# A change to a kernel

A Trainium2 kernel in Tile. Each change is traced through the code before it is run; then its result is given, and at the end why.

## The inputs

From the reference program:

~~~python
D_MODEL = 1024
BATCH = 1
SEQ = 256
DEPTH = 1
MLA_HEADS = 8
MLA_Q_LORA = 384
MLA_KV_LORA = 256
MLA_DN = 64
MLA_DR = 32
MLA_DV = 64
ROPE_THETA = 10000.0
Q_BLOCK = 128
SSM_HEADS = 16
SSM_HEAD_DIM = 64
SSM_D_INNER = SSM_HEADS * SSM_HEAD_DIM
SSM_GROUPS = 4
SSM_STATE = 64
SSM_CONV = 5
SSM_CHUNK = 128
SSM_CONV_DIM = SSM_D_INNER + 2 * SSM_GROUPS * SSM_STATE
CNV_CH = 512
CNV_WIDTH = 31
N_EXPERTS = 32
TOP_K = 4
D_FF = 1024
SWIGLU_LIMIT = 7.0
SWIGLU_ALPHA = 1.702
MOE_BLOCK = 128
DN_ALPHA = (2 * DEPTH) ** 0.25
DN_BETA = (8 * DEPTH) ** -0.25
IN_SIZES = (MLA_Q_LORA, MLA_KV_LORA, MLA_DR,
            SSM_D_INNER, SSM_CONV_DIM, 2 * SSM_HEADS,
            CNV_CH, CNV_CH,
            3 * D_MODEL)
N_IN = sum(IN_SIZES)
kernel_name = "hybrid_mla_ssd_conformer_moe_deepnorm"
~~~

The reference program's inputs, by name, type and shape:

~~~text
x: float32 [1, 256, 1024]
w_in: float32 [1, 1024, 7360]
b_in: float32 [1, 7360]
mla_q_norm: float32 [1, 384]
mla_kv_norm: float32 [1, 256]
mla_w_uq: float32 [1, 384, 768]
mla_w_ukv: float32 [1, 256, 1024]
w_br_attn: float32 [1, 512, 1024]
ssm_conv_w: float32 [1, 5, 1536]
ssm_conv_b: float32 [1, 1536]
ssm_dt_bias: float32 [1, 2, 16]
ssm_a_log: float32 [1, 2, 16]
ssm_d: float32 [1, 16]
ssm_norm: float32 [1, 1024]
w_br_ssm: float32 [1, 1024, 1024]
cnv_dw_w: float32 [1, 31, 512]
cnv_dw_b: float32 [1, 512]
cnv_ln_g: float32 [1, 512]
cnv_ln_b: float32 [1, 512]
w_br_conv: float32 [1, 512, 1024]
b_br_conv: float32 [1, 1024]
w_out: float32 [1, 1024, 1024]
ln1_g: float32 [1, 1024]
ln1_b: float32 [1, 1024]
router_w: float32 [1, 1024, 32]
router_b: float32 [1, 32]
moe_w_gate_up: float32 [1, 32, 1024, 2048]
moe_b_gate_up: float32 [1, 32, 2048]
moe_w_down: float32 [1, 32, 1024, 1024]
moe_b_down: float32 [1, 32, 1024]
ln2_g: float32 [1, 1024]
ln2_b: float32 [1, 1024]
~~~

## The kernel

This version passes the check below. Parts that the changes do not touch are left out, as marked.

~~~python
from contextlib import ExitStack
import numpy as np
import concourse.bass as bass
import concourse.tile as tile
from concourse import mybir
from concourse._compat import with_exitstack
F32 = mybir.dt.float32
F32R = mybir.dt.float32r
I32 = mybir.dt.int32
U32 = mybir.dt.uint32
AF = mybir.ActivationFunctionType
ALU = mybir.AluOpType
AX = mybir.AxisListType
PSUM = bass.MemoryType.PSUM
P = 128
D = 1024
S = 256
KT = D // P
# ... lines 19 to 22 left out
NE = 32
FF = 1024
CAP = 64
TINY = 32
TOP = CAP + TINY
# ... lines 28 to 30 left out
RSQRT_SEED = float(0x5F3759DF)
# ... lines 32 to 38 left out
MANUAL = {mybir.EngineType.PE}
# ... lines 40 to 54 left out
def _plan():
    blocks, phase = [], {}
    r = np.arange
    def proj(off):
        cols = off + r(P) if np.isscalar(off) else off
        for kt in range(KT):
# ... lines 61 to 106 left out
VEC = {}
# ... lines 108 to 118 left out
def _consts():
    cols = [[], []]
    n = [0, 0]
    def add(name, a, part=0):
        a = np.asarray(a, np.float32)
        CST[name] = (part, n[part], a.shape[1])
        n[part] += a.shape[1]
# ... lines 126 to 128 left out
    add("ones", np.ones((P, P)))
# ... lines 130 to 140 left out
    add("iota_s", np.broadcast_to(np.arange(1, P + 1), (P, P)))
    e, n_ = np.arange(2 * NE) // 2, np.arange(2 * NE) % 2
    add("sel", (((p[:, None] // NE) % 2) == n_) & (p[:, None] % NE == e))
    slot = np.stack([p % CAP, p % TINY, p % TINY + CAP, p + TOP, p + TOP + P], 1) + 1
    add("slot", slot)
# ... lines 146 to 148 left out
def tile_trunk(ctx, tc, xT_d, xn_d, wf_d, vec_d, row_d, rw_d, cst_d, cst2_d, rope_d, ln1_d, ln2_d,
               bgu_d, bdn_d, wgu_d, wdn_d, out_d):
    nc = tc.nc
    V, A, T, PO = nc.vector, nc.scalar, nc.tensor, nc.gpsimd
# ... lines 153 to 155 left out
    def mm(name, shape=None):
        return psp.tile(shape or [P, 512], F32, tag="mm", name=name, bufs=4)
    def sm(name, shape=None):
        return psp.tile(shape or [P, 512], F32, tag="sm", name=name, bufs=4)
    cst = [p0.tile(list(CONSTS.shape), F32, name="cst"), None]
    def C(name, a=0, b=None):
        i, o, w = CST[name]
        return cst[i][:, o + a:o + (w if b is None else b)]
    def W(name, i):
        o, _ = VEC[name]
# ... lines 166 to 170 left out
    def slot(n, name, shape, dt=F32):
        return rings[n].tile(shape, dt, tag=f"r{n}", name=name, bufs=1)
    def open_ring(name, lo, hi):
        pool = ctx.enter_context(tc.tile_pool(name=name, bufs=1, side="right", reuse_waits="tile"))
        rings.update({n: pool for n in range(lo, hi)})
    open_ring("ring", 0, NR[0])
    wps, frs, xhs, mix, early = [ExitStack() for _ in range(5)]
# ... lines 178 to 181 left out
    m0 = early.enter_context(tc.tile_pool(name="m0", bufs=1, side="right"))
    vec = wp.tile([P, NV], F32, name="vec")
    xraw = slot(0, "xraw", [P, KT, S])
    xh = fx.tile([P, KT, S], F32R, name="xh")
    xl = fx.tile([P, KT, S], F32R, name="xl")
# ... lines 187 to 190 left out
    def unit(u):
        if u not in units:
# ... lines 193 to 197 left out
            for a in range(0, UB, n):
                b = slice(a, a + n)
                A.copy(h[:, b], raw[:, b])
# ... lines 201 to 218 left out
    for q in range(4):
        sl = slice(2 * q, 2 * q + 2)
        nc.sync.dma_start(xraw[:, sl], xT_d[:, sl])
        A.copy(xh[:, sl], xraw[:, sl])
# ... lines 223 to 225 left out
    cst[1] = m1.tile(list(CONSTS2.shape), F32, name="cst2")
# ... lines 227 to 235 left out
    def acc3(ps, nk, mh, ml):
        for k in range(nk):
            wh, wl = nxt()
            T.matmul(ps, wh, mh(k), start=(k == 0), stop=False)
            T.matmul(ps, wh, ml(k), start=False, stop=False)
            T.matmul(ps, wl, mh(k), start=False, stop=(k == nk - 1))
    def rsqrt(r, v, t):
        V.tensor_scalar(r.bitcast(I32), v.bitcast(I32), -0.5, RSQRT_SEED, op0=ALU.mult, op1=ALU.add)
        for _ in range(3):
# ... lines 245 to 247 left out
    def proj(name):
        ps = mm(name, [P, S])
        acc3(ps, KT, lambda k: xh[:, k], lambda k: xl[:, k])
        return ps
    def split(dst_h, dst_l, src):
        A.copy(dst_h, src)
        last["dve"] = V.tensor_sub(dst_l, src, dst_h.bitcast(F32))
    nh = sum(VEC["clb"])
# ... lines 256 to 262 left out
    def tmp(name, shape=None, tag="t1", bufs=4, dt=F32, pool=None):
        return (pool or m1).tile(shape or [P, S], dt, tag=tag, name=name, bufs=bufs)
    ups, cpr = slot(5, "ups", [P, 4 * (S + 30) + 2 * S]), None
# ... lines 266 to 268 left out
    cbc = slot(6, "cbc", [P, 8, S])
# ... lines 270 to 274 left out
    xs = slot(7, "xs", [P, 8, S])
    sz = slot(8, "sz", [P, 8, S])
    vkt = slot(4, "vkt", [P, 6 * S])
    vt = vkt[:, 0:4 * S].rearrange("p (c n) -> p c n", c=2)
    krr, tab = vkt[:, 4 * S:5 * S], vkt[:, 5 * S:6 * S]
    qts = slot(2, "qts", [P, 4, 2, S])
    kts = slot(3, "kts", [P, 4, 2, S])
# ... lines 282 to 290 left out
    def colsum(name, t):
        ps = sm(name, [P, 2])
        for c in range(2):
            T.matmul(ps[:, c:c + 1], t[:, c * P:(c + 1) * P], C("ones", 0, 1), start=True, stop=True)
        return ps
    def fold(name, src):
        t = tmp(name)
        V.tensor_reduce(t, src.rearrange("p c n -> p n c"), axis=AX.X, op=ALU.add)
        return t
    def spread(name, col):
        ps = sm(name, [P, S])
        for c in range(2):
            T.matmul(ps[:, c * P:(c + 1) * P], col[:, c:c + 1].to_broadcast([P, P]), C("ident"),
                     start=True, stop=True)
        return ps
    def rstd(name, ps, n, eps):
        w = m1.tile([P, 3, 2], F32, tag="rst", name=name + "w", bufs=4)
        V.tensor_scalar(w[:, 0], ps, 1.0 / n, eps, op0=ALU.mult, op1=ALU.add)
        rsqrt(w[:, 1], w[:, 0], w[:, 2])
        return w[:, 1]
    def do_cnv(c):
        pa = proj(f"pa{c}")
        at = tmp(f"cav{c}")
        A.activation(at, pa, AF.Identity, bias=W("b_a", c), scale=1.0)
        yield
        pg = proj(f"pg{c}")
        th = tmp(f"cth{c}")
        A.activation(th, pg, AF.Tanh, bias=W("b_g", c), scale=0.5)
# ... lines 319 to 338 left out
        V.scalar_tensor_tensor(dst, th, 1.0, acc, op0=ALU.add, op1=ALU.mult)
    def do_dt(_):
        sc = m0
        pdt = sm("pdt", [P, 2, NE])
        for c in range(2):
            T.transpose(pdt[:, c], dts[0][64:96, c * P:(c + 1) * P], C("ident")[64:96, 64:96])
        dtb = row[:, 0:NE]
        dtr = sc.tile([P, 2, NE], F32, name="dtr")
        V.tensor_tensor(dtr, pdt, dtb.unsqueeze(1).to_broadcast([P, 2, NE]), op=ALU.add)
        ee = sc.tile([P, 2, NE], F32, name="ee")
        A.activation(ee, dtr, AF.Abs)
        A.activation(ee, ee, AF.Exp, scale=-1.0)
        sv = sc.tile([P, 2, NE], F32, name="sv")
# ... lines 352 to 354 left out
        zz = sc.tile([P, 2, NE], F32, name="zz")
        V.tensor_mul(zz, sv, sv)
        qq = sc.tile([P, 2, NE], F32, name="qq")
# ... lines 358 to 360 left out
        V.scalar_tensor_tensor(qq, qq, 1.0, sv, op0=ALU.add, op1=ALU.mult)
        V.tensor_scalar(dtr, dtr, 0.0, 0.5, op0=ALU.max, op1=ALU.mult)
        V.tensor_add(dtv, dtr, qq)
        V.tensor_scalar_mul(dtv, dtv, 2.0)
        na = sc.tile([P, NE], F32, name="na")
# ... lines 366 to 368 left out
        A.copy(selr, C("addm", 0, NE))
        yield
        r2s = []
        for c in range(2):
            pr = sm(f"pr{c}", [P, 2, 16])
            for dr in range(2):
                m = (("slf", "uf"), ("ub", "slb"))[dr][c]
                T.matmul(pr[:, dr], C(m), av[:, c, dr * 16:dr * 16 + 16], start=True, stop=True)
# ... lines 377 to 379 left out
            r2 = sc.tile([P, 2, NE], F32, name=f"r2{c}")
# ... lines 381 to 383 left out
        for c, r2 in enumerate(r2s):
            prt = sm(f"prT{c}", [64, P])
            T.transpose(prt, r2.rearrange("p a e -> p (a e)"), C("ident"))
            cs = slice(c * P, (c + 1) * P)
            A.copy(csT[:, cs], prt)
# ... lines 389 to 392 left out
    def do_kr(_):
# ... lines 394 to 399 left out
        pkk = sm("pkk", [P, S])
        T.matmul(pkk, C("addm")[0:64], kro[0:64], start=True, stop=True)
        A.copy(krr, pkk)
    def do_cqn(_):
        parts = ((0, 3, "qn"), (3, 2, "kvn"))
        sqs = slot(1, "csq", [P, 5, S])
        A.activation(sqs, cq, AF.Square)
        sums = [fold(f"c{lo}f", sqs[:, lo:lo + n]) for lo, n, _ in parts]
        yield
        ws = [rstd(f"c{lo}", colsum(f"c{lo}s", t), n * P, 1e-6) for (lo, n, _), t in zip(parts, sums)]
        yield
        rs = [spread(f"c{lo}r", w) for (lo, _, _), w in zip(parts, ws)]
        for (lo, n, gn), r in zip(parts, rs):
            for t in range(n):
                V.scalar_tensor_tensor(cq[:, lo + t], cq[:, lo + t], W(gn, t), r, op0=ALU.mult, op1=ALU.mult)
                split(cqh[:, lo + t], cql[:, lo + t], cq[:, lo + t])
    def do_z(t):
        pz = proj(f"pz{t}")
        th = tmp(f"zth{t}")
        A.activation(th, pz, AF.Tanh, bias=W("b_z", t), scale=0.5)
        zv = tmp(f"zv{t}")
        A.activation(zv, pz, AF.Identity, bias=W("b_z", t), scale=0.5)
        V.scalar_tensor_tensor(sz[:, t], th, 1.0, zv, op0=ALU.add, op1=ALU.mult)
    def do_v(_):
        pv = [mm(f"pv{c}") for c in range(2)]
# ... lines 425 to 432 left out
        for c in range(2):
            A.copy(vt[:, c], pv[c])
    def do_qk(j):
        for i in range(2):
            pq = mm(f"pq{j}{i}", [P, S])
            acc3(pq, 3, lambda k: cqh[:, k], lambda k: cql[:, k])
            n_, r_ = (slice(0, 64), slice(64, 128)) if i == 0 else (slice(64, 128), slice(0, 64))
            A.copy(qts[n_, j, i], pq[n_])
            V.tensor_mul(qts[r_, j, i], pq[r_], tab[r_])
            A.copy(kts[r_, j, i], krr[r_])
        pkn = mm(f"pkn{j}", [P, S])
        acc3(pkn, 2, lambda k: cqh[:, 3 + k], lambda k: cql[:, 3 + k])
        A.copy(kts[0:64, j, 0], pkn[0:64])
        A.copy(kts[64:128, j, 1], pkn[64:128])
    def do_att(j):
        qt, kt_ = qts[:, j], kts[:, j]
        if j == 0:
            att["pe"] = slot(0, "pe", [P, 4, 2, S])
            att["pt"] = slot(1, "pt", [P, 2, 2, 2, S])
        pes = []
        pscs = [mm(f"psc{j}{qb}", [P, 2, S]) for qb in range(2)]
# ... lines 454 to 471 left out
        for qb, pe in enumerate(pes):
            ptp = mm(f"ptp{j}{qb}", [P, 2, 2, P])
            for i in range(2):
                for kb in range(2):
                    T.transpose(ptp[:, i, kb], pe[:, i, kb * P:(kb + 1) * P], C("ident"))
            A.copy(pt_[:, :, :, qb * P:(qb + 1) * P], ptp)
        yield
        po = mm(f"po{j}", [P, S])
# ... lines 480 to 485 left out
    def do_mid(_):
        early.close()
        m2s.append(mix.enter_context(tc.tile_pool(name="m2", bufs=1, side="right", reuse_waits="tile")))
    def do_ssd(g):
        m2 = m2s[0]
        cb = tmp(f"cb{g}", [P, 6, P], tag="cb", bufs=1, pool=m2)
        gp_ = slice((g % 2) * 64, (g % 2) * 64 + 64)
        for s in range(2):
            pcb = sm(f"pcb{g}{s}", [P, S])
            T.matmul(pcb, bmat[gp_, g // 2, s * P:(s + 1) * P], cmat[gp_, g // 2], start=True, stop=True)
            dg = pcb[:, s * P:(s + 1) * P]
            V.tensor_mul(cb[:, s], dg, C("uf"))
            V.tensor_mul(cb[:, 2 + s], dg, C("ub"))
            A.copy(cb[:, 4 + s], pcb[:, (1 - s) * P:(2 - s) * P])
        xd = tmp(f"xd{g}", [P, 2, 2, 256], tag="xd", bufs=1, pool=m2)
        for c in range(2):
            ptx = sm(f"ptx{g}{c}", [P, 256])
            for i in range(2):
                T.transpose(ptx[:, i * P:(i + 1) * P], xs[:, 2 * g + i, c * P:(c + 1) * P], C("ident"))
# ... lines 505 to 510 left out
        for dr in range(2):
            yield
            src_c, far = dr, 1 - dr
            fs = slice(far * P, (far + 1) * P)
# ... lines 515 to 517 left out
            for hh in range(2):
                pb = sm(f"pcs{g}{dr}{hh}", [P, 2, S])
# ... lines 520 to 537 left out
        py = sm(f"py{g}", [P, 2, S])
        for pr_ in range(2):
            for n_, (dr, full) in enumerate(((0, True), (1, True), (0, False), (1, False))):
# ... lines 541 to 568 left out
    def do_conf(_):
# ... lines 570 to 576 left out
        V.tensor_tensor(cacc, cacc, rm.unsqueeze(1).to_broadcast([P, 4, S]), op=ALU.subtract)
# ... lines 578 to 584 left out
        V.tensor_tensor(cacc, cacc, r.unsqueeze(1).to_broadcast([P, 4, S]), op=ALU.mult)
# ... lines 586 to 592 left out
    def do_g(d):
        for key in ("gc", "ga", "gs"):
            pg = proj(f"pg_{key}{d}")
            th = fr.tile([P, S], F32, tag="gth", name=f"th_{key}{d}", bufs=3 * NAHEAD)
            A.activation(th, pg, AF.Tanh, bias=W("b_" + key, d), scale=0.5)
# ... lines 598 to 601 left out
    def do_br(d):
        yc = gths["gc", d]
        pc = sm(f"ybc{d}", [P, S])
        acc3(pc, 4, lambda k: cvh[:, k], lambda k: cvl[:, k])
        V.scalar_tensor_tensor(yc, pc, W("bbc", d), yc, op0=ALU.add, op1=ALU.mult)
        for key, hh, ll, n in (("ga", oth, otl, 4), ("gs", ssh, ssl, 8)):
            yield
            th = gths[key, d]
            pb = sm(f"yb_{key}{d}", [P, S])
# ... lines 611 to 623 left out
    def ring_tile(name, n=None):
# ... lines 625 to 627 left out
        return slot(SLOTS[n % NR[4]], f"ew{n}_{name}", [P, 2048])
    def do_pre(n):
        e, u = divmod(n, 12)
        assert n == nload[0]
        t = ring_tile(f"{e}_{u}")
# ... lines 633 to 638 left out
    def load(e, u, n=None):
        if (e, u) in pre:
            return pre.pop((e, u))
        t = ring_tile(f"{e}_{u}", n)
# ... lines 643 to 651 left out
    live = {}
# ... lines 653 to 658 left out
    with tc.manual_schedule(engines=MANUAL):
# ... lines 660 to 662 left out
    lnp = ctx.enter_context(tc.tile_pool(name="lnp", bufs=1, side="right"))
    rw = lnp.tile([P, KT, NE], F32, name="rw")
    bgu_t = lnp.tile([P, 1024], F32R, name="bgu_t")
    bdn_t = lnp.tile([P, 512], F32R, name="bdn_t")
    rcs = lnp.tile([P, 2, NE], F32, name="rcs")
    lnr = lnp.tile([16, P], F32, name="lnr")
    lgb = lnp.tile([P, 2, KT], F32, name="lgb")
    V.tensor_copy(lgb.rearrange("p i k -> p (i k)"), vec[:, VEC["lng"][0]:VEC["lng"][0] + 2 * KT])
# ... lines 671 to 680 left out
    def biases():
        for t_, d_, n in ((bgu_t, bgu_d, 1024), (bdn_t, bdn_d, 512)):
            b_ = wp.tile([P, UB, P], F32, tag="raw", name=f"bst{n}", bufs=3).rearrange("p b n -> p (b n)")[:, 0:n]
            nc.sync.dma_start(b_, d_)
            A.copy(t_, b_)
            V.tensor_sub(t_[64:128], b_[64:128], t_[64:128].bitcast(F32))
    def router_weights():
        w2 = fr.tile([P, S], F32, tag="gth", name="rwb", bufs=3 * NAHEAD).rearrange("p (k e) -> p k e", k=KT)
        V.tensor_tensor(w2, rw, lgb[:, 1].unsqueeze(2).to_broadcast([P, KT, NE]), op=ALU.mult)
        V.tensor_reduce(rcs[:, 1], w2.rearrange("p k e -> p e k"), axis=AX.X, op=ALU.add)
        V.tensor_tensor(rw, rw, lgb[:, 0].unsqueeze(2).to_broadcast([P, KT, NE]), op=ALU.mult)
        V.tensor_reduce(rcs[:, 0], rw.rearrange("p k e -> p e k"), axis=AX.X, op=ALU.add)
        ps = sm("prcs", [P, 2, NE])
        T.matmul(ps, C("ones"), rcs, start=True, stop=True)
        V.tensor_copy(rcs, ps)
# ... lines 696 to 698 left out
    with tc.manual_schedule(engines=MANUAL):
        for n_, (kind, i) in enumerate(ORDER[N_MIX + 1:], N_MIX + 1):
            advance(kind, i)
            if kind == "g" and all(k != "g" for k, _ in ORDER[n_ + 1:]):
# ... lines 703 to 713 left out
    pw = [[sm(f"pw{c}{n}") for n in range(2)] for c in range(2)]
    held = []
    def out(group, c, ns):
        for kk, wh, wl in group:
            for i, (st, mv) in enumerate(((mxh, wh), (mxh, wl), (mxl, wh))):
# ... lines 719 to 721 left out
    with tc.manual_schedule(engines=MANUAL):
# ... lines 723 to 727 left out
                        last["sp"] = nc.sync.dma_start(xn[:, c], xn_d[c * P:(c + 1) * P])
                    A.mul(xn[:, c], xn[:, c], DN_ALPHA)
            if k < 5:
                for c in range(2):
                    out(held, c, (0, 1))
                held = []
    def ln_steps(mv, st):
        r, v, t = mv[:, 3:4], mv[:, 1:2], mv[:, 2:3]
        steps = [lambda: V.bn_aggr(mv[:, 0:2], st), lambda: V.tensor_scalar_add(v, v, 1e-5),
                 lambda: V.tensor_scalar(r.bitcast(I32), v.bitcast(I32), -0.5, RSQRT_SEED,
                                         op0=ALU.mult, op1=ALU.add)]
        for _ in range(3):
            steps += [lambda: V.tensor_mul(t, r, v),
                      lambda: V.scalar_tensor_tensor(t, t, -0.5, r, op0=ALU.mult, op1=ALU.mult),
                      lambda: V.scalar_tensor_tensor(r, t, 1.5, r, op0=ALU.add, op1=ALU.mult)]
        return steps
    def zip_run(*lists):
        for i in range(max(map(len, lists))):
            for l in lists:
                if i < len(l):
                    l[i]()
    while extra:
        with tc.issue_after(last["sp"].ins):
            last["sp"] = extra.pop(0)()
    wps.close()
    open_ring("ring4", NR[3], NR[4])
    do_pre(NR[3])
    while extra:
        extra.pop(0)()
    mo = ctx.enter_context(tc.tile_pool(name="mo", bufs=1, reuse_waits="tile"))
    nh_, nl_ = [t.rearrange("p (c n) -> p c n", c=2) for t in hi_lo("n")]
    acc = xn
    x1t = [mo.tile([P, KT, P], F32, tag="xg", name=f"x1t{c}", bufs=2) for c in range(2)]
    raw = mo.tile([P, D], F32, name="rawx")
    xgx = raw.rearrange("p (k n) -> p k n", k=KT)
    blt = mo.tile([P, NE, 2], F32R, name="blt")
    Gm = [mo.tile([P, NE], F32, name=f"Gm{c}") for c in range(2)]
# ... lines 765 to 770 stand in the diff
    ch = chain.enter_context(tc.tile_pool(name="ch", bufs=1, reuse_waits="tile"))
    pl, prk = [None, None], [None, None]
    Pm = [ch.tile([P, NE], F32, name=f"Pm{c}") for c in range(2)]
    eq = [ch.tile([P, 4, NE], F32, name=f"eq{c}") for c in range(2)]
    v8 = [ch.tile([P, 8], F32, name=f"v8{c}") for c in range(2)]
    nrm = ch.tile([P, 2, D], F32, name="nrm")
    def residual(c, n):
        ns = slice(n * 512, (n + 1) * 512)
        V.scalar_tensor_tensor(xn[:, c, ns], pw[c][n], 0.5, xn[:, c, ns], op0=ALU.mult, op1=ALU.add)
    def bns(c, n):
        V.bn_stats(lnv[c][1][:, n], xn[:, c, n * 512:(n + 1) * 512])
    def ln_row(i):
        pb = bank(i, f"lnr{i}", [P, 4, P])
        for k in range(4):
            r = i * 4 + k
            T.matmul(pb[:, k], C("ident")[0:16, r:r + 1].to_broadcast([16, P]), lnr, start=True, stop=True)
        return pb.rearrange("p a b -> p (a b)")
    def turn(c):
        for hf in range(2):
            ptp = mm(f"x1tp{c}{hf}", [P, 4, P])
            for k in range(4):
                kk = hf * 4 + k
                T.transpose(ptp[:, k], xn[:, c, kk * P:(kk + 1) * P], C("ident"))
            A.copy(x1t[c][:, hf * 4:hf * 4 + 4], ptp)
    def raw_logits(c, ks=range(KT)):
        if pl[c] is None:
            pl[c] = sm(f"plg{c}", [P, NE])
        for k in ks:
            T.matmul(pl[c], x1t[c][:, k], rw[:, k], start=(k == 0), stop=(k == KT - 1))
    def norm(c):
        mv = lnv[c][0]
        V.scalar_tensor_tensor(mv[:, 4:5], mv[:, 0:1], -1.0, mv[:, 3:4], op0=ALU.mult, op1=ALU.mult)
        for dst in (nh_, nrm):
            A.activation(dst[:, c], xn[:, c], AF.Identity, bias=mv[:, 4:5], scale=mv[:, 3:4])
    def low(c, n, eng):
        h = slice(n * 512, (n + 1) * 512)
        eng.tensor_tensor(nl_[:, c, h], nrm[:, c, h], nh_[:, c, h].bitcast(F32), op=ALU.subtract)
    def choose(c):
# ... lines 809 to 812 left out
        return [
# ... lines 814 to 818 left out
            lambda: V.tensor_tensor(eq[c], C("iota_e").unsqueeze(1).to_broadcast([P, 4, NE]),
                                    f8[:, 0:4].unsqueeze(2).to_broadcast([P, 4, NE]), op=ALU.is_equal),
            lambda: V.tensor_reduce(Pm[c], eq[c].rearrange("p k e -> p e k"), axis=AX.X, op=ALU.add)]
    def ranks(c):
        if c == 0:
            prk[0] = sm("prk0", [P, NE])
        T.matmul(prk[c], C("uf"), Pm[c], start=(c == 0), stop=True)
        if c == 0:
            prk[1] = sm("prk1", [P, NE])
            T.matmul(prk[1], C("ones"), Pm[0], start=True, stop=False)
# ... lines 829 to 836 left out
        V.tensor_tensor(gq, eq[c], ge.unsqueeze(2).to_broadcast([P, 4, NE]), op=ALU.mult)
        V.tensor_reduce(Gm[c], gq.rearrange("p k e -> p e k"), axis=AX.X, op=ALU.add)
    def onehot(dst, c, e0):
        V.tensor_tensor(dst[:, c], C("iota_s", 0, CAP).unsqueeze(1).to_broadcast([P, 2, CAP]),
                        rank[c][:, e0:e0 + 2].unsqueeze(2).to_broadcast([P, 2, CAP]), op=ALU.is_equal)
    def gather(pg, c, oh, parts=(0, 1)):
        for i in parts:
            src = (nh_, nl_)[i]
            for hf in range(2):
                T.matmul(pg[hf], oh, src[:, c, hf * 512:(hf + 1) * 512],
                         start=(c == 0 and i == 0), stop=(c == 1 and i == 1))
    def xcopy(dst, src, k):
        if k % 2:
            V.tensor_scalar(dst, src, lgb[:, 0, k:k + 1], lgb[:, 1, k:k + 1], op0=ALU.mult, op1=ALU.add)
        else:
            A.activation(dst, src, AF.Identity, scale=lgb[:, 0, k:k + 1], bias=lgb[:, 1, k:k + 1])
    def spread_rows(dst, src, name):
        for hf in range(2):
            pT = sm(f"pgt{name}{hf}", [P, 4, P])
            for k in range(4):
                T.transpose(pT[:, k], src(4 * hf + k), C("ident"))
            for k in range(4):
                xcopy(dst[:, 4 * hf + k], pT[:, k], 4 * hf + k)
    def rowk(k):
        return raw[:, k * P:(k + 1) * P]
    def pair(oh, c):
        return oh[:, c].rearrange("p r s -> p (r s)")
    def bias_lhs(e):
        bl = mo.tile([P, 2, CAP], F32R, tag="bl", name=f"bl{e}", bufs=2)
        V.tensor_copy(bl, blt[:, e].bitcast(F32).unsqueeze(2).to_broadcast([P, 2, CAP]))
        return bl.rearrange("p a b -> p (a b)")
    PO.memset(rankT.bitcast(F32), 0.0)
    with tc.manual_schedule():
        def part(c, n):
            out(held, c, (n,))
        def stats(c, n):
            residual(c, n)
            bns(c, n)
        l0, l1 = [ln_steps(*lnv[c]) for c in range(2)]
        out(held[:2], 0, (0, 1))
        for n in range(2):
            out(held[2:], 0, (n,))
            stats(0, n)
        part(1, 0)
        zip_run(l0, [lambda: None] * 2 + [lambda: residual(1, 0), lambda: None, lambda: None, lambda: bns(1, 0)])
        turn(0)
        part(1, 1)
        raw_logits(0, range(0, 4))
        stats(1, 1)
        turn(1)
        norm(0)
        raw_logits(0, range(4, KT))
        zip_run(l1, [lambda: None] * 5 + choose(0))
        norm(1)
        for n in range(2):
            low(0, n, PO)
        low(1, 0, PO)
        raw_logits(1)
        xg0 = mo.tile([P, KT, P], F32, tag="xg", name="xg0", bufs=2)
        lnt = ch.tile([P, 2, D], F32, name="lnt")
        for i in range(2):
            nc.sync.dma_start(lnt[:, i], ln1_d[i].partition_broadcast(P))
        ranks(0)
        zip_run(choose(1), [lambda: None, lambda: V.tensor_mul(rank[0], Pm[0], prk[0]),
                            lambda: onehot(ohp[0], 0, 0)])
        pg = [mm(f"pgx0{hf}") for hf in range(2)]
        gather(pg, 0, pair(ohp[0], 0), (0,))
        ranks(1)
        gather(pg, 0, pair(ohp[0], 0), (1,))
        V.tensor_mul(rank[1], Pm[1], prk[1])
# ... lines 907 to 912 stand in the diff
        gather(pg, 1, pair(ohp[0], 1))
        A.copy(raw[:, 0:512], pg[0])
        V.tensor_copy(raw[:, 512:D], pg[1])
        A.copy(blt.rearrange("p e n -> p (e n)"), C("sel"))
        bl0 = bias_lhs(0)
        spread_rows(xg0, rowk, "0")
        prt = sm("prt", [NE, 2, P])
        for c in range(2):
            T.transpose(prt[:, c], rank[c], C("ident"))
        A.mul(lnt, lnt, DN_ALPHA)
        gates(0)
        gates(1)
        last["ch"] = V.tensor_copy(cmx[96:P], cmx[96:P])
        A.copy(rankT[0:NE], prt.rearrange("e c t -> e (c t)"))
        A.copy(idr, C("ident"))
        for c in range(2):
            PO.tensor_tensor(acc[:, c], nrm[:, c], lnt[:, 0], op=ALU.mult)
            PO.tensor_tensor(acc[:, c], acc[:, c], lnt[:, 1], op=ALU.add)
    chain.close()
    ex = ctx.enter_context(tc.tile_pool(name="ex", bufs=1, reuse_waits="tile"))
    psums.close()
    pse = ctx.enter_context(tc.tile_pool(name="pse", bufs=1, space=PSUM))
# ... lines 935 to 941 stand in the diff
        gv = ex.tile([P, 256], F32, tag="gv", name=f"gv{name}", bufs=2)
        V.tensor_scalar_min(gv, ps[:, 0:256], LIMIT)
        sg = ex.tile([P, 256], F32, tag="sg", name=f"sg{name}", bufs=2)
        A.activation(sg, gv, AF.Tanh, scale=0.5 * SIG_ALPHA)
        uv = ex.tile([P, 256], F32, tag="uv", name=f"uv{name}", bufs=2)
        V.tensor_scalar(uv, ps[:, 256:512], LIMIT, -LIMIT, op0=ALU.min, op1=ALU.max)
        V.scalar_tensor_tensor(gv, sg, 1.0, gv, op0=ALU.add, op1=ALU.mult)
        V.scalar_tensor_tensor(uv, uv, 1.0, gv, op0=ALU.add, op1=ALU.mult)
        return uv
    def turned(uv, name, pT=None):
        if pT is None:
            pT = sm(f"pT{name}", [P, 2, P])
        for j in range(2):
            T.transpose(pT[:, j], uv[:, j * P:(j + 1) * P], C("ident"))
        hT = ex.tile([P, 2, P], F32, tag="hT", name=f"hT{name}", bufs=4)
        A.activation(hT, pT, AF.Copy, scale=0.5)
        return hT
    def gate_slots(lhs, e, name):
        pgs = sm(f"pgs{name}", [P, 1])
        for c in range(2):
            l = lhs(c).bitcast(F32)
            n = l.shape[-1]
            for h in range(P // n):
                T.matmul(pgs[h * n:(h + 1) * n], l, Gm[c][:, e:e + 1], start=(c == 0), stop=(c == 1))
        gsl = ex.tile([P, 1], F32, tag="gsl", name=f"gsl{name}", bufs=2)
        V.tensor_copy(gsl, pgs)
        return gsl
# ... lines 969 to 975 stand in the diff
    def scatter(pos, c, sc, ys, start=True):
        for i, y in enumerate(ys):
            for n in range(2):
                r = slice(n * 64, (n + 1) * 64)
                T.matmul(pos[n], sc[r, c * P:(c + 1) * P], y[r], start=(start and i == 0), stop=(i == 1))
    def add(c, n, po):
        dst = acc[:, c, n * 512:(n + 1) * 512]
        V.tensor_add(dst, dst, po)
    def flush(prev):
        if prev:
            e, sc, yh, yl = prev
            for c in range(2):
                pos = [sm(f"pos{e}{c}{n}") for n in range(2)]
# ... lines 989 to 1079 stand in the diff
            V.tensor_scalar(oh[:, c], C("iota_s"), rank[c][:, e:e + 1], -float(TOP + part * P),
                            op0=ALU.subtract, op1=ALU.is_equal)
        return oh
    def heavy_gather(e, part, ohx):
        nm = f"{e}h{part}"
        pg = [sm(f"pgx{nm}{hf}") for hf in range(2)]
        for c in range(2):
            gather(pg, c, ohx[:, c])
        rows = []
        for i in range(4):
            r = ex.tile([P, 256], F32, tag=("gv", "uv")[i % 2], name=f"raw{nm}{i}", bufs=2)
            (V.tensor_copy if i % 2 else A.copy)(r, pg[i // 2][:, i % 2 * 256:(i % 2 + 1) * 256])
            rows.append(r)
        spread_rows(xgx, lambda k: rows[k // 2][:, k % 2 * P:(k % 2 + 1) * P], nm)
    def heavy(e, part, wt, cur):
        nm = f"{e}h{part}"
        ohx = heavy_onehot(e, part)
        heavy_gather(e, part, ohx)
        bls = [blt[:, e, n:n + 1].to_broadcast([P, P]) for n in range(2)]
        qs = [(h, q) for q in range(2) for h in range(2)]
        ps = {hq: bank(i, f"pGU{nm}{hq[0]}{hq[1]}") for i, hq in enumerate(qs)}
        for h, q in qs:
            T.matmul(ps[h, q], bls[h], bgu_t[:, q * 512:(q + 1) * 512], start=True, stop=False)
        for k in range(KT):
            for h, q in qs:
                T.matmul(ps[h, q].rearrange("p (g n) -> p g n", g=2), xgx[:, k], quarter(wt[k], h, q),
                         start=False, stop=(k == KT - 1))
        gsl = gate_slots(lambda c: ohx[:, c], e, nm)
        _, sc, yh, yl = cur
        scatter_lhs(e, 3 + part, sc, nm)
        hT = {hq: turned(swiglu(ps[hq], f"{nm}_{hq[0]}{hq[1]}"), f"{nm}_{hq[0]}{hq[1]}") for hq in qs}
        for n in range(2):
            pY = bank(n, f"pY{nm}{n}")
            T.matmul(pY, bls[n], bdn_t, start=True, stop=False)
            for b in range(2):
                for h in range(2):
                    for j in range(2):
                        T.matmul(pY, hT[h, b][:, j], wt[KT + 2 * b + h][:, j, n * 512:(n + 1) * 512],
                                 start=False, stop=(b == 1 and h == 1 and j == 1))
            weigh(pY, gsl, yh, yl)
            for c in range(2):
                po = sm(f"pos{nm}{c}{n}")
                for i, y in enumerate((yh, yl)):
                    T.matmul(po, sc[:, c * P:(c + 1) * P], y, start=(i == 0), stop=(i == 1))
                add(c, n, po)
    parked = (ex.tile([P, S], F32R, name="sc"), ex.tile([P, 512], F32R, name="yh"),
              ex.tile([P, 512], F32R, name="yl"))
    ENG = mybir.EngineType
    ALL = (ENG.PE, ENG.Activation, ENG.DVE, ENG.Pool, ENG.SP)
# ... lines 1129 to 1134 stand in the diff
        more = e // 2 + 1 < NE // 2
        if e % 2 == 0:
            oh, xg = ohn, xgn
            if more:
                ohn = mo.tile([P, 2, 2, CAP], F32R, tag="ohp", name=f"ohp{e + 2}", bufs=2)
                xgn = mo.tile([P, KT, P], F32, tag="xg", name=f"xg{e + 2}", bufs=2)
                with tc.issue_after(last["ch"].ins):
                    for c in range(2):
                        onehot(ohn, c, e + 2)
        def fill(arm, e=e, more=more):
            if more and e % 2 == 0:
                pg = [sm(f"pgx{e}{arm}{hf}") for hf in range(2)]
                for c in range(2):
                    gather(pg, c, pair(ohn, c))
                A.copy(raw[:, 0:512], pg[0])
                V.tensor_copy(raw[:, 512:D], pg[1])
            elif more:
                spread_rows(xgn, rowk, f"{e}{arm}")
        wt = [load(e, u) for u in range(12)]
        bl = nbl
        if e + 1 < NE:
            nbl = bias_lhs(e + 1)
        if e == NE - 1:
            flush(prev)
            prev = None
            free = [nload[0] + i for i in range(4)]
            with tc.If(count(NE, ALL) > TOP):
                for x in range(NE):
                    with tc.If(count(x, ALL) > TOP):
# ... lines 1164 to 1179 stand in the diff
        st2 = ex.tile([P, 2, 2, 6], F32, name="st2")
        _, sc, yh, yl = prev
# ... lines 1182 to 1188 stand in the diff
        def add1(n):
            dst = acc[:, 1, n * 512:(n + 1) * 512]
            V.tensor_add(dst, dst, pz[1][n])
            pz[1][n] = dst
        def bns2(c, n):
            V.bn_stats(st2[:, c, n], pz[c][n])
        def finish(c):
            yo, mv = acc[:, c], mv2[:, c]
            mean, rs = mv[:, 0:1], mv[:, 3:4]
            lo, hi = slice(0, 512), slice(512, D)
            def scaled(n, q):
                A.activation(yo[:, q], pz[c][n], AF.Identity, bias=mv[:, 4:5], scale=rs)
                V.tensor_tensor(yo[:, q], yo[:, q], lg[n], op=ALU.mult)
            def low1():
                if c:
                    V.scalar_tensor_tensor(yo[:, lo], yo[:, lo], mean, lg[0], op0=ALU.subtract, op1=ALU.mult)
                else:
                    scaled(0, lo)
            def high():
                scaled(1, hi)
                for i in range(2):
                    q = slice(512 + i * 256, 768 + i * 256)
                    PO.tensor_tensor(yo[:, q], yo[:, q], lb[i], op=ALU.add)
            def low2():
                if c:
                    V.scalar_tensor_tensor(yo[:, lo], yo[:, lo], rs, lg[2], op0=ALU.mult, op1=ALU.add)
                else:
                    V.tensor_tensor(yo[:, lo], yo[:, lo], lg[2], op=ALU.add)
            def store():
                for q in (lo, hi):
                    nc.sync.dma_start(out_d[c * P:(c + 1) * P, q], yo[:, q])
            return low1, high, low2, store
        total(0)
        total(1)
        lg = [ln_row(i) for i in range(4)]
        lb = [ex.tile([P, 256], F32, tag="hT", name=f"lb{i}", bufs=4) for i in range(2)]
        for i in range(2):
            A.copy(lb[i], lg[3][:, i * 256:(i + 1) * 256])
# ... lines 1227 to 1243 left out
def pack(inputs):
    f = {k: np.asarray(v) for k, v in inputs.items()}
    x = f["x"][0]
    src = {k: f[k][0] for k in ("w_in", "mla_w_uq", "mla_w_ukv", "w_br_attn", "w_br_ssm", "w_br_conv", "w_out")}
    wf = np.zeros((NU * UB, P, P), np.float32)
    for i, (name, k0, cols) in enumerate(BLOCKS):
        wf[i] = src[name][k0:k0 + P][:, cols]
# ... lines 1251 to 1281 left out
    kp = lambda a: a.reshape(KT, P, -1).transpose(1, 0, 2)
# ... lines 1283 to 1292 left out
def kernel(**inputs):
# ... lines 1294 to 1298 left out
    for name in _INS:
        a = packed[name]
        arrays[f"in_{name}_dram"] = a
        args.append(nc.dram_tensor(f"in_{name}_dram", a.shape, mybir.dt.from_np(a.dtype), kind="ExternalInput").ap())
# ... lines 1303 to 1307 left out
~~~

## The check

Each version is built for the chip and then run in the instruction-level simulator with its race detector on. The run must end, and the outputs must be finite and agree with the reference within bounds. A version can fail by a data race, a semaphore race, a deadlock, NaN or inf, wrong values, a read of memory that it has not written, or a refusal by the build. The simulator fills memory that was never written with NaN and refuses most reads of bytes that still belong to an earlier tile. Tile gives a tile its slot at its first write; tiles of one tag take their slots in the order in which the code first writes them, while other ready work may be reordered; a deadlock over slots is found when the kernel is built. The race detector takes semaphore waits and drains, with what follows from them, as order. Queue order serves between TensorE's matmuls and transposes, except in the row-tile case below; on another engine it does not order a compute instruction's write after an earlier compute instruction's read, whatever the distance. It also counts as data races, when nothing orders them, two engines on one PSUM bank and 32-partition quadrant, reads included; two matmuls from different row tiles of one tiling mode into one bank and quadrant; and two Pool instructions in which different Q7 cores both read or both write the same 16 partitions, the cores being counted from each operand's start partition. A wait on an engine's compute instruction covers its earlier compute instructions. Most reads of SBUF or PSUM bytes last written under another tensor's name are refused, padding included.

## Change 1, to the kernel above

~~~diff
--- before.py
+++ after.py
@@ -765,6 +765,8 @@
     rank = [mo.tile([P, NE], F32, name=f"rank{c}") for c in range(2)]
     rankT = mo.tile([P, S], F32R, name="rankT")
     cnt = mo.tile([P, NE + 1], I32, name="cnt")
+    flag = mo.tile([P, 3, NE], I32, name="flag")
+    base = mo.tile([P, NE], F32, name="base")
     idr = mo.tile([P, P], F32R, name="idr")
     ohp = [mo.tile([P, 2, 2, CAP], F32R, tag="ohp", name=f"ohp{t}", bufs=2) for t in range(1)]
     chain = ExitStack()
@@ -907,6 +909,13 @@
         onehot(ohp[0], 1, 0)
         low(1, 1, V)
         V.tensor_copy(cnt[96:P, 0:NE], prk[1][96:P])
+        pn = mm("pn", [P, NE])
+        for c in range(2):
+            T.matmul(pn, C("ones"), Pm[c], start=(c == 0), stop=(c == 1))
+        V.tensor_scalar(base, pn, float(CAP), float(CAP), op0=ALU.is_gt, op1=ALU.mult)
+        V.tensor_scalar(flag[:, 0], pn, float(TINY), None, op0=ALU.is_gt)
+        V.tensor_scalar(flag[:, 1], pn, float(CAP), None, op0=ALU.is_gt)
+        V.scalar_tensor_tensor(flag[:, 2], pn, float(TINY), flag[:, 1], op0=ALU.is_le, op1=ALU.add)
         cmx = ch.tile([P, 1], F32, name="cmx")
         V.tensor_reduce(cmx[96:P], prk[1][96:P], axis=AX.X, op=ALU.max)
         V.tensor_copy(cnt[96:P, NE:NE + 1], cmx[96:P])
@@ -935,7 +944,7 @@
     def bank(i, name, shape=None):
         return pse.tile(shape or [P, 512], F32, tag=f"g{i}", name=name, bufs=1)
     def sm(name, shape=None):
-        return pse.tile(shape or [P, 512], F32, tag="sm", name=name, bufs=4)
+        return pse.tile(shape or [P, 512], F32, tag="sm", name=name, bufs=3)
     def quarter(w, h, q):
         return w.rearrange("p (g n) -> p g n", g=2)[:, :, h * 512 + q * 256:h * 512 + (q + 1) * 256]
     def swiglu(ps, name):
@@ -969,7 +978,10 @@
     def scatter_lhs(e, slot_, sc, name):
         pbr = sm(f"pbr{name}", [P, S])
         T.matmul(pbr, idr[:, e:e + 1].to_broadcast([P, P]), rankT, start=True, stop=True)
-        V.tensor_scalar(sc, pbr, C("slot", slot_, slot_ + 1), None, op0=ALU.is_equal)
+        if slot_ == 1:
+            V.tensor_scalar(sc, pbr, base[:, e:e + 1], C("slot", 1, 2), op0=ALU.subtract, op1=ALU.is_equal)
+        else:
+            V.tensor_scalar(sc, pbr, C("slot", slot_, slot_ + 1), None, op0=ALU.is_equal)
     def weigh(pY, gsl, yh, yl):
         A.activation(yh, pY, AF.Copy, scale=gsl)
         V.scalar_tensor_tensor(yl, pY, gsl, yh.bitcast(F32), op0=ALU.mult, op1=ALU.subtract)
@@ -989,91 +1001,111 @@
                 scatter(pos, c, sc, (yh, yl))
                 for n in range(2):
                     add(c, n, pos[n])
-    def light(e, oh, xg, bl, wt, prev, cur, fill):
-        s_ = slice((e % 2) * CAP, (e % 2 + 1) * CAP)
-        ps = [bank(2 + q, f"pGU{e}{q}") for q in range(2)]
-        for q in range(2):
-            T.matmul(ps[q], bl, bgu_t[:, q * 512:(q + 1) * 512], start=True, stop=False)
+    def grp(t, g):
+        return t[g * TINY:(g + 1) * TINY]
+    def expert(e, oh, xg, bl, wt, prev, cur, fill):
+        many, over, four = flags(e, ALL3)
+        many_pe, four_pe = many, four
+        lo = (e % 2) * CAP
+        s_ = slice(lo, lo + CAP)
         _, sc, yh, yl = cur
-        for k in range(KT):
-            for q in range(2):
-                for h in range(2):
-                    T.matmul(ps[q][h * 64:(h + 1) * 64].rearrange("p (g n) -> p g n", g=2), xg[:, k, s_],
-                             quarter(wt[k], h, q), start=False, stop=(k == KT - 1))
-            if k == 1:
-                fill("l") if e % 2 else flush(prev)
-            if k == 5:
-                gsl = gate_slots(lambda c: oh[:, c, e % 2], e, f"{e}")
-        pY = bank(0, f"pY{e}")
-        T.matmul(pY, bl, bdn_t, start=True, stop=False)
-        uv = [swiglu(ps[q], f"{e}_{q}") for q in range(2)]
-        flush(prev) if e % 2 else fill("l")
-        scatter_lhs(e, 0, sc, f"{e}")
-        pT = bank(1, f"pT{e}", [P, 2, 2, P])
-        hT = [turned(uv[q], f"{e}_{q}", pT[:, q]) for q in range(2)]
+        fills = lambda: fill("")
+        first, second = (fills, lambda: flush(prev)) if e % 2 else (lambda: flush(prev), fills)
+        ohs = ex.tile([P, 2, TINY], F32R, tag="ohs", name=f"ohs{e}", bufs=2)
+        for c in range(2):
+            V.tensor_scalar(ohs[:, c], C("iota_s", 0, TINY), base[:, e:e + 1], rank[c][:, e:e + 1],
+                            op0=ALU.add, op1=ALU.is_equal)
+        xs_ = ex.tile([P, KT, TINY], F32, tag="xsm", name=f"xsm{e}", bufs=2)
+        A.copy(xs_, xg[:, :, lo:lo + TINY])
+        with tc.If(over):
+            with pe_order():
+                pg = sm(f"pgs{e}m", [P, KT, TINY])
+                for k in range(KT):
+                    for c in range(2):
+                        for i, src in enumerate((nh_, nl_)):
+                            T.matmul(pg[:, k], src[:, c, k * P:(k + 1) * P], ohs[:, c],
+                                     start=(c == 0 and i == 0), stop=(c == 1 and i == 1))
+                for k in range(KT):
+                    xcopy(xs_[:, k], pg[:, k], k)
+        pL = [bank(2 + q, f"pGL{e}{q}") for q in range(2)]
+        pS = bank(4, f"pGS{e}")
+        for k0 in range(0, KT, 2):
+            with tc.If(many_pe):
+                with pe_order():
+                    if k0 == 0:
+                        for q in range(2):
+                            T.matmul(pL[q], bl, bgu_t[:, q * 512:(q + 1) * 512], start=True, stop=False)
+                    for k in (k0, k0 + 1):
+                        for q in range(2):
+                            for h in range(2):
+                                T.matmul(pL[q][h * 64:(h + 1) * 64].rearrange("p (g n) -> p g n", g=2),
+                                         xg[:, k, s_], quarter(wt[k], h, q), start=False, stop=(k == KT - 1))
+            with tc.If(four_pe):
+                with pe_order():
+                    if k0 == 0:
+                        for g, (h, q) in enumerate(QUARTERS):
+                            T.matmul(grp(pS, g), bl[:, g * TINY:(g + 1) * TINY].bitcast(F32),
+                                     bgu_t[:, q * 512:(q + 1) * 512].bitcast(F32), start=True, stop=False)
+                    for k in (k0, k0 + 1):
+                        for g, (h, q) in enumerate(QUARTERS):
+                            T.matmul(grp(pS, g).rearrange("p (g n) -> p g n", g=2), xs_[:, k],
+                                     quarter(wt[k], h, q), start=False, stop=(k == KT - 1))
+            if k0 == 0:
+                with pe_order():
+                    first()
+        with tc.If(many):
+            uv = [swiglu(pL[q], f"{e}_{q}") for q in range(2)]
+        with tc.If(four):
+            uc = swiglu(pS, f"{e}s")
+        with pe_order():
+            second()
+        pYL, pYS = bank(0, f"pYL{e}"), bank(1, f"pYS{e}")
+        with tc.If(many):
+            with pe_order():
+                gL = gate_slots(lambda c: oh[:, c, e % 2], e, f"{e}")
+                scatter_lhs(e, 0, sc, f"{e}")
+                T.matmul(pYL, bl, bdn_t, start=True, stop=False)
+                pT = sm(f"pT{e}", [P, 2, 2, P])
+                hL = [turned(uv[q], f"{e}_{q}", pT[:, q]) for q in range(2)]
+        with tc.If(four):
+            with pe_order():
+                gS = gate_slots(lambda c: ohs[:, c], e, f"{e}s")
+                for n in range(2):
+                    T.matmul(grp(pYS, 2 * n), bl[:, n * CAP:n * CAP + TINY].bitcast(F32), bdn_t.bitcast(F32),
+                             start=True, stop=False)
+                hS = turned(uc, f"{e}s")
         for b in range(2):
-            for h in range(2):
-                for j in range(2):
-                    lhs = hT[b][:, j, h * CAP:(h + 1) * CAP]
-                    for n in range(2):
-                        T.matmul(pY[n * 64:(n + 1) * 64], lhs, wt[KT + 2 * b + h][:, j, n * 512:(n + 1) * 512],
-                                 start=False, stop=(b == 1 and h == 1 and j == 1))
-        weigh(pY, gsl, yh, yl)
-    def tiny(nm, e, oh, xg, bl, wt, cur, slot_, first, second):
-        ps = bank(2, f"pGU{nm}")
-        quarters = [(h, q) for h in range(2) for q in range(2)]
-        _, sc, yh, yl = cur
-        def grp(t, g):
-            return t[g * TINY:(g + 1) * TINY]
-        for g, (h, q) in enumerate(quarters):
-            T.matmul(grp(ps, g), bl[:, g * TINY:(g + 1) * TINY].bitcast(F32),
-                     bgu_t[:, q * 512:(q + 1) * 512].bitcast(F32), start=True, stop=False)
-        for k in range(KT):
-            for g, (h, q) in enumerate(quarters):
-                T.matmul(grp(ps, g).rearrange("p (g n) -> p g n", g=2), xg[:, k],
-                         quarter(wt[k], h, q), start=False, stop=(k == KT - 1))
-            if k == 1:
-                first()
-            if k == 5:
-                gsl = gate_slots(oh, e, nm)
-        pY = bank(0, f"pY{nm}")
-        for n in range(2):
-            T.matmul(grp(pY, 2 * n), bl[:, n * CAP:n * CAP + TINY].bitcast(F32), bdn_t.bitcast(F32),
-                     start=True, stop=False)
-        uv = swiglu(ps, nm)
-        second()
-        scatter_lhs(e, slot_, sc, nm)
-        hT = turned(uv, nm, bank(1, f"pT{nm}", [P, 2, P]))
-        for b in range(2):
-            for h in range(2):
-                g = 2 * h + b
-                for j in range(2):
-                    for n in range(2):
-                        T.matmul(grp(pY, 2 * n + j), hT[:, j, g * TINY:(g + 1) * TINY],
-                                 wt[KT + 2 * b + h][:, j, n * 512:(n + 1) * 512],
-                                 start=(j == 1 and (b, h) == (0, 0)), stop=((b, h) == (1, 1)))
-        weigh(pY, gsl, yh, yl)
-    def small(e, oh, xg, bl, wt, prev, cur, fill):
-        lo = (e % 2) * CAP
-        both = (lambda: fill("t"), lambda: flush(prev))
-        tiny(f"{e}t", e, lambda c: oh[:, c, e % 2, 0:TINY], xg[:, :, lo:lo + TINY], bl, wt, cur, 1,
-             *(both if e % 2 else both[::-1]))
-    def extra_chunk(e, bl, wt, cur):
-        nm = f"{e}m"
-        oh = ex.tile([P, 2, TINY], F32R, tag="ohm", name=f"oh{nm}", bufs=1)
-        for c in range(2):
-            V.tensor_scalar(oh[:, c], C("iota_s", 0, TINY), rank[c][:, e:e + 1], -float(CAP),
-                            op0=ALU.subtract, op1=ALU.is_equal)
-        pg = sm(f"pg{nm}", [P, KT, TINY])
-        for k in range(KT):
-            for c in range(2):
-                for i, src in enumerate((nh_, nl_)):
-                    T.matmul(pg[:, k], src[:, c, k * P:(k + 1) * P], oh[:, c],
-                             start=(c == 0 and i == 0), stop=(c == 1 and i == 1))
-        xg = ex.tile([P, KT, TINY], F32, tag="xge", name=f"xg{nm}", bufs=1)
-        for k in range(KT):
-            xcopy(xg[:, k], pg[:, k], k)
-        tiny(nm, e, lambda c: oh[:, c], xg, bl, wt, cur, 2, lambda: flush(cur), lambda: None)
+            with tc.If(many_pe):
+                with pe_order():
+                    for h in range(2):
+                        for j in range(2):
+                            for n in range(2):
+                                T.matmul(pYL[n * 64:(n + 1) * 64], hL[b][:, j, h * CAP:(h + 1) * CAP],
+                                         wt[KT + 2 * b + h][:, j, n * 512:(n + 1) * 512],
+                                         start=False, stop=(b == 1 and h == 1 and j == 1))
+            with tc.If(four_pe):
+                with pe_order():
+                    for h in range(2):
+                        down_quarter(pYS, hS, wt[KT + 2 * b + h], b, h)
+        with tc.If(many):
+            weigh(pYL, gL, yh, yl)
+        with tc.If(over):
+            with pe_order():
+                flush(cur)
+        with tc.If(four):
+            with pe_order():
+                scatter_lhs(e, 1, sc, f"{e}s")
+                weigh(pYS, gS, yh, yl)
+    QUARTERS = [(h, q) for h in range(2) for q in range(2)]
+    def down_quarter(pY, hT, w, b, h):
+        g = 2 * h + b
+        for j in range(2):
+            for n in range(2):
+                T.matmul(grp(pY, 2 * n + j), hT[:, j, g * TINY:(g + 1) * TINY],
+                         w[:, j, n * 512:(n + 1) * 512],
+                         start=(j == 1 and (b, h) == (0, 0)), stop=((b, h) == (1, 1)))
+    def pe_order():
+        return tc.manual_schedule(engines={mybir.EngineType.PE})
     def heavy_onehot(e, part):
         oh = ex.tile([P, 2, P], F32R, tag="sg", name=f"ohx{e}h{part}", bufs=2)
         for c in range(2):
@@ -1129,6 +1161,11 @@
     def count(e, engines):
         return nc.values_load(cnt[P - 1:P, e:e + 1], engines=engines, min_val=0, max_val=S,
                               skip_runtime_bounds_check_because="a count of the 256 tokens")
+    ALL3 = (ENG.PE, ENG.Activation, ENG.DVE)
+    def flags(e, engines):
+        return [nc.values_load(flag[0:1, i, e:e + 1], engines=engines, min_val=0, max_val=1,
+                               skip_runtime_bounds_check_because="a comparison or a sum of two that exclude each other")
+                for i in range(3)]
     ohn, xgn, nbl = ohp[0], xg0, bl0
     prev = None
     for e in range(NE):
@@ -1164,16 +1201,7 @@
                         for part in range(2):
                             heavy(x, part, [load(x, u, free[u % 4]) for u in range(12)], (f"{x}x", *parked))
         cur = (e, *parked)
-        rv = count(e, (ENG.PE, ENG.Activation, ENG.DVE))
-        with tc.If(rv <= TINY) as few:
-            with tc.manual_schedule(engines={mybir.EngineType.PE}):
-                small(e, oh, xg, bl, wt, prev, cur, fill)
-        with few.Else():
-            with tc.manual_schedule(engines={mybir.EngineType.PE}):
-                light(e, oh, xg, bl, wt, prev, cur, fill)
-            with tc.If(rv > CAP):
-                with tc.manual_schedule(engines={mybir.EngineType.PE}):
-                    extra_chunk(e, bl, wt, cur)
+        expert(e, oh, xg, bl, wt, prev, cur, fill)
         prev = cur
     with tc.manual_schedule():
         mv2 = ex.tile([P, 2, 5], F32, name="mv2")
@@ -1182,7 +1210,7 @@
         pz = [[None, None], [None, None]]
         def total(c):
             for n in range(2):
-                pz[c][n] = sm(f"pz{c}{n}")
+                pz[c][n] = bank(4, "pz11") if c and n else sm(f"pz{c}{n}")
                 if c == 0:
                     T.matmul(pz[c][n], C("ident"), acc[:, c, n * 512:(n + 1) * 512], start=True, stop=False)
             scatter(pz[c], c, sc, (yh, yl), start=(c == 1))
~~~

### Trace

1. Hunks in order.
 - mo pool: adds `flag` [P,3,32] I32 (384 B) and `base` [P,32] F32 (128 B).
 - Router block: `pn = mm("pn", ...)`, two matmuls, four VectorE writes into `base` and `flag`.
 - pse pool: `sm` goes from bufs=4 to 3.
 - `scatter_lhs`: slot 1 now subtracts `base`.
 - `light`, `tiny`, `small` and `extra_chunk` give way to `expert`, which uses banks g0 to g4, tags `ohs`, `xsm`, `gv`, `sg`, `uv`, `hT`, `gsl`, and many `tc.If` blocks.
 - `flags` loads three registers on three engines.
 - The If/Else dispatch becomes one call to `expert`.
 - `pz11` moves to bank 4.

2. `pn`: which bank does it take? The mm tag is written by x1tp00, x1tp01, x1tp10, x1tp11, pgx00, pgx01, then pn. With 4 slots pn takes the slot of x1tp10, whose last reader is `A.copy(x1t[c]...)` in `turn(1)`, earlier in the manual order. `Pm[1]` is written by `choose(1)`, which is zipped in before `ranks(1)`. Both exist before the matmul, and the group has start at c=0 and stop at c=1. It holds.

3. Flag values at counts 20, 50 and 80. `base` is 0, 0, 64. flag0 (>32) is 0, 1, 1. flag1 (>64) is 0, 0, 1. flag2 = (pn<=32)+flag1 is 1, 0, 1. The STT has one PSUM input and one SBUF input, so the rule of one PSUM tensor input per VectorE instruction is kept. It reads `flag[:, 1]` just after the same engine wrote it, and Tile tracks that read-after-write. The `values_load` of `flag[0:1, i, e:e+1]` reads bytes written on all 128 partitions.

4. Slot arithmetic. At count 80, `rank - base == p%32+1` selects ranks 65..96. At count 20 it selects 1..32. An unrouted token has rank 0 and gives -64 or 0, which never equals 1..32. `ohs` compares iota+base with rank, giving the same set. `base[:, e:e+1]` and `C("slot", 1, 2)` are both fp32, so the equal-dtype rule for two pointer scalars is met.

5. PSUM banks. The printed `bank` calls name g0..g4, five banks; `sm` adds three; total eight, which is the 8-bank limit. Do three `sm` slots suffice? `flush` holds two. `fill` holds two, or one per transposed half. The `many` down block holds pgs, pbr, then pT, each drained by its own reader. `heavy_gather` holds two pg, then a pT after the rows are copied. `total` takes pz00, pz01, pz10, with pz11 on g4. No cycle here.

6. Accumulation groups. `pS` has four 32-row column tiles, each with its own start; the zero region is bank × quadrant, so the groups do not clear each other. `pYL` opens with a full 128-row start; its later 64-row writes add. `pYS` opens quadrants 0 and 2 through the bias and quadrants 1 and 3 through `start=(j == 1 and (b, h) == (0, 0))`. All four are opened before they accumulate. The partial sums sit in separate banks across the interleaved `If` blocks.

7. Parked tiles. `first`/`second` flush `prev` before the new `scatter_lhs` rewrites `sc`. At count 80, `weigh(pYL...)`, `flush(cur)`, then `scatter_lhs(e, 1, ...)` and `weigh(pYS...)` follow in that order. At count 50, only the first `weigh` runs and the next expert flushes it. Values agree.

8. Names. `fill("")` gives pgx00 at e=0, equal to the earlier mm tile's name. Would a repeated name be refused? The kernel that passes calls `flush(prev)` in both `light` and `small`, with the same `pos{e}{c}{n}`, and is built with those repeats. The reuse therefore gives no refusal.

9. SBUF growth: `ohs` 2×256 B and `xsm` 2×1 KiB replace one 256 B and one 1 KiB tile, plus 512 B in mo. That is about 1.75 KiB; the total cannot be formed from printed lines.

10. The ex tags, counted at e=0. `uv = [swiglu(pL[q], ...) for q in range(2)]` in the first `If(many)` writes `uv0_0` and `uv0_1`. Both carry `tag="uv", bufs=2`, so both slots are taken. `swiglu` returns exactly these tiles. Their last readers are the transposes of `turned(uv[q], ...)`, in the later block `hL = [...]`.

11. Between the two stands `with tc.If(four): uc = swiglu(pS, f"{e}s")`. It writes a third tile, `uv0s`, of the same tag. Its slot must be that of `uv0_0` or `uv0_1`, each freed only after its `turned(uv[q], ...)`. So the write in the `four` block waits for a transpose in a block that the code places after it. Both bodies are traced whatever the flags are at run time, so counts do not matter.

12. Do the other tags rescue it? `gv` is read last by the final STT of each `swiglu`, and `sg` earlier, so both free in time. `hT` needs three of four, `gsl` two of two. Only `uv` is short. In the old code `light` had two `uv` tiles and `tiny` one, in opposite arms, `light`'s two consumed before a third was written; `heavy` consumes each by `turned` at once.

13. Could the scheduler move the `hL` block ahead of the `uc` block? Nothing in `hL` needs `uc`, and `pe_order` fixes only TensorE's order. But an `If` is scheduled as a discrete unit, and the `uc` block cannot be split to let the transposes through. Hoisting one whole conditional past another would be needed; no printed line asks for it, and the Trainium skill does not say that it occurs. In code order, the third `uv` cannot get a slot.

14. Remaining: `pYL`, `pYS`, `pL` and `pS` have one buffer each, and their readers (`swiglu`, `weigh`) precede the next expert's writes. No race stands out.

15. Weighing: arithmetic, banks and parked tiles close. The live count of tag `uv` (three against `bufs=2`) does not, and it is met at e=0 while building, before any value is computed. The forecast is a slot deadlock, with doubt only over whether whole `If` blocks may be reordered.

Verdict before the run: it deadlocks (chance of passing: 22 in 100).

### Result

The version passed the check.

## Why change 1 passed

A near version deadlocked:

~~~text
DeadlockException: Deadlock detected!
Tile pz11_30132 (needed by I-30134, InstMatmult from kernel.py::992) is waiting for a slot of tag 'sm' of pool 'pse' (bufs=3); all of that tag's slots are held by pz00_30123, pz01_30125, pz10_30131.
If the tiles on a line above must be live at the same time, raise bufs= for their tag or give some of them another tag.
  line 1332, in kernel: with tile.TileContext(nc) as tc:
~~~

From that version to this one:

~~~diff
--- before.py
+++ after.py
@@ -1211,5 +1211,5 @@
         def total(c):
             for n in range(2):
-                pz[c][n] = sm(f"pz{c}{n}")
+                pz[c][n] = bank(4, "pz11") if c and n else sm(f"pz{c}{n}")
                 if c == 0:
                     T.matmul(pz[c][n], C("ident"), acc[:, c, n * 512:(n + 1) * 512], start=True, stop=False)
~~~

The place that broke in the near version was the tail. The change cuts the expert pool's `sm` from `bufs=4` to `bufs=3`, while `total(0)` and `total(1)` keep four accumulators live. They run under `tc.manual_schedule()`, and the later `add1`, `bns2` and `finish` read them only after both calls. The first three fill the tag.

The near version's message says so: `pz11` waits for a slot of `sm`, all held by `pz00`, `pz01` and `pz10`. That version still wrote `sm(f"pz{c}{n}")` for all four. The differing line, `bank(4, "pz11") if c and n else ...`, sends the fourth to tag `g4`. Its last tile, `pGS31`, is read last by `swiglu(pS, ...)`, before the tail, so the slot is free. The budget holds: g0 to g4 plus three `sm` make eight banks, the PSUM page's limit.

The deciding rule, from the message, is that tiles live together need as many slots as there are tiles.

The `uv` tag also holds. Likely the later `many` block, which runs `turned(uv[q], ...)`, is scheduled before the `four` block that needs a slot. It does not depend on `uc`, and ready work may be reordered. No run shows that order.

On a chip. No chip run of this version is shown, and a pass in the simulator leaves that open.

The trace in hindsight. Step 13 went wrong. It granted that "Nothing in `hL` needs `uc`", yet concluded "In code order, the third `uv` cannot get a slot." It took code order as binding between two `If` blocks.

A block being a discrete unit forbids interleaving its contents with outside instructions; it does not forbid moving the whole block. The check states that other ready work may be reordered, while tiles of one tag take their slots in the order in which the code first writes them. The `hL` block first writes tags `sm`, `gsl`, `hT`, at e=0 `sc`, and, through `pYL`, `g0`; the `four` block with `uc` first writes `gv`, `sg` and `uv`. They share none, and the body of that `four` block holds no TensorE instruction, and TensorE is the only engine `pe_order` fixes. That was visible before the run.

Step 11's claim that the wait points at a later block is sound, but a wait on movable work is no cycle. The passing version therefore lacks the fault named.

Step 5 did list `pz11` on g4, without saying why three `sm` slots would fail there or why g4 is free. Step 12 was wrong in a side remark: in the old code `tiny` ran not only in the arm opposite `light` but also after it in the same arm, through `extra_chunk`.

To carry over. When a change lowers `bufs` on a shared tag, count the tiles live together in every user, above all under a full `manual_schedule`, where the readers cannot move ahead of what is written before them on their own engine. Where the schedule is free, call a slot wait a deadlock only after checking that the releasing block depends on the waiting one or is held behind it.
